# A change to a kernel

A Trainium2 kernel in Tile for eight cores. Each change is traced through the code before it is run; then its result is given, and at the end why.

## The inputs

From the reference program:

~~~python
D_MODEL = 1024
BATCH = 1
SEQ = 1024
DEPTH = 1
ATT_GROUPS = ((128, 1), (512, 4), (2048, 16))
ATT_HEADS_PER_GROUP = 4
ATT_HEADS = ATT_HEADS_PER_GROUP * len(ATT_GROUPS)
ATT_HEAD_DIM = 128
ATT_BLOCK = 128
ATT_W = ATT_HEADS * ATT_HEAD_DIM
ATT_OUT_W = ATT_HEADS_PER_GROUP * ATT_HEAD_DIM
RET_HEADS = 4
RET_QK_DIM = D_MODEL // RET_HEADS
RET_V_DIM = 2 * D_MODEL // RET_HEADS
RET_QK_W = RET_HEADS * RET_QK_DIM
RET_V_W = RET_HEADS * RET_V_DIM
RET_CHUNK = 128
D_FF = 4 * D_MODEL
IN_SPLITS = (ATT_W, ATT_W, ATT_W, RET_QK_W, RET_QK_W, RET_V_W, RET_V_W, D_MODEL, D_MODEL)
IN_W = sum(IN_SPLITS)
EPS = 1e-6
kernel_name = 'hybrid_dilated_attention_retention_block'
_drawn_inputs = setup_float32
def setup_float32(seed: int = 0) -> dict:
    key = jax.random.key(0)
    ks = jax.random.split(key, 14)
    def nrm(k, shape, scale):
        return scale * jax.random.normal(k, shape, jnp.float32)
    return {
        'x': nrm(ks[0], (BATCH, SEQ, D_MODEL), 1.0),
        'norm1_g': 1.0 + nrm(ks[1], (DEPTH, D_MODEL), 0.02),
        'w_in': nrm(ks[2], (DEPTH, D_MODEL, IN_W), D_MODEL ** -0.5),
        'q_norm_g': 1.0 + nrm(ks[3], (DEPTH, ATT_HEADS, ATT_HEAD_DIM), 0.02),
        'k_norm_g': 1.0 + nrm(ks[4], (DEPTH, ATT_HEADS, ATT_HEAD_DIM), 0.02),
        'ret_gn_g': 1.0 + nrm(ks[5], (DEPTH, RET_V_W), 0.02),
        'ret_gn_b': nrm(ks[6], (DEPTH, RET_V_W), 0.02),
        'w_proj_a': nrm(ks[7], (DEPTH, ATT_OUT_W, D_MODEL), ATT_OUT_W ** -0.5),
        'w_proj_b': nrm(ks[8], (DEPTH, RET_V_W, D_MODEL), RET_V_W ** -0.5),
        'w_out': nrm(ks[9], (DEPTH, D_MODEL, D_MODEL), D_MODEL ** -0.5),
        'norm2_g': 1.0 + nrm(ks[10], (DEPTH, D_MODEL), 0.02),
        'w_up': nrm(ks[11], (DEPTH, D_MODEL, D_FF), D_MODEL ** -0.5),
        'w_down': nrm(ks[12], (DEPTH, D_FF, D_MODEL), D_FF ** -0.5),
    }
def setup_float32(seed=0):
    import zlib
    import numpy as np
    out = dict(_drawn_inputs(seed))
    spreads = {}
    factors = {'norm1_g': 3.518,
     'q_norm_g': 8.0,
     'k_norm_g': 8.0,
     'ret_gn_g': 8.0,
     'ret_gn_b': 8.0,
     'norm2_g': 11.417}
    for name, (base, spread) in spreads.items():
        noise = np.random.default_rng([zlib.crc32(name.encode()), seed]).standard_normal(out[name].shape)
        drawn = base * np.exp(spread * noise) if base else spread * noise
        out[name] = jnp.asarray(drawn.astype(out[name].dtype))
    for name, factor in factors.items():
        out[name] = (out[name] * factor).astype(out[name].dtype)
    return out
def setup_inputs():
    return {k: jnp.asarray(v).astype(jnp.bfloat16) for k, v in setup_float32(0).items()}
~~~

## The kernel

This version passes the check below. Parts that the changes do not touch are left out, as marked.

~~~python
import numpy as np
import ml_dtypes
import concourse.bass as bass
from concourse import mybir
BF = mybir.dt.bfloat16
F32 = mybir.dt.float32
ALU = mybir.AluOpType
ACT = mybir.ActivationFunctionType
EPS = 1e-6
P = 128
NEG = -1.0e30
MANUAL = {mybir.EngineType.PE}
LNEXP = "natural_log_exp_and_others"
GROUPS = [list(range(8))]
def input_shard_spec():
    return {"x": (None, ("core_a", "core_b", "hbm"), None)}
def _att_bias():
    i = np.arange(128)[:, None].astype(np.float64)
    j = np.arange(128)[None, :].astype(np.float64)
    out = np.zeros((4, 128, 3, 256), np.float32)
    for p in range(4):
        for g, dil in enumerate((1, 4, 16)):
# ... lines 23 to 33 left out
def _ret_table():
    b = np.arange(128)[:, None].astype(np.float64)
    c = np.arange(1024)[None, :].astype(np.float64)
    out = np.zeros((4, 128, 1024), np.float64)
    for p in range(4):
        lg = np.log(1.0 - 2.0 ** (-5.0 - p))
        d = c - b
        out[p] = np.where(d >= 0, np.exp(lg * np.maximum(d, 0.0)), 0.0) / 16.0
    return out.astype(ml_dtypes.bfloat16)
def _consts():
    eye = np.eye(128, dtype=np.float32)
    E = np.zeros((128, 4, 224), np.float32)
    for r in range(4):
        for i in range(r, 128, 4):
            E[i, r, 96 + (i - r) // 4] = 1.0
    H = np.zeros((128, 516), np.float32)
    for l in range(128):
        H[l, 4 * l + 3] = 1.0
    return np.concatenate([eye, E.reshape(128, 896), H], axis=1).astype(ml_dtypes.bfloat16)
def kernel(tc, ins, outs):
# ... lines 54 to 60 left out
    wup_d = ins["w_up"][0].rearrange("(k p) c -> p k c", p=P)
    wdn_d = ins["w_down"][0].rearrange("(k p) c -> p k c", p=P)
    c_bias = nc.inline_tensor(_att_bias(), name="c_bias")
    c_ret = nc.inline_tensor(_ret_table(), name="c_ret")
    c_mat = nc.inline_tensor(_consts(), name="c_mat")
    pid = nc.partition_id()
    odd = pid % 2
    spid = nc.sync.partition_id()
    pair = nc.sync.snap(spid // 2, min_val=0, max_val=3)
    s_odd = nc.sync.snap(spid % 2, min_val=0, max_val=1)
    s_even = nc.sync.snap(1 - s_odd, min_val=0, max_val=1)
    o_pair = nc.sync.snap(pair & (s_odd * 3), min_val=0, max_val=3)
    e_pair = nc.sync.snap(pair & (s_even * 3), min_val=0, max_val=3)
    gpid = nc.gpsimd.partition_id()
    ppair = nc.gpsimd.snap(gpid // 2, min_val=0, max_val=3)
    vec, act, pe, pool, sp = nc.vector, nc.scalar, nc.tensor, nc.gpsimd, nc.sync
    def bank(ps, tag, dtype=F32, name=None):
        n = 512 if dtype == F32 else 1024
        return ps.tile([P, n], dtype, tag=tag, name=name or tag)
    with tc.sbuf_pool(name="base", bufs=1, side="left") as base, \
            tc.sbuf_pool(name="wlate", bufs=1, side="left") as wl:
        ident = base.tile([P, 128], BF, name="ident")
        ones = base.tile([P, 128], BF, name="ones")
        sr = base.tile([P, 16, 512], BF, name="sr")
        send = sr[:, 0:8, :]
        recv = sr[:, 8:16, :]
        gat = sr[:].rearrange("p (r a) f -> p r (a f)", a=2)
        x_own = base.tile([P, 1024], BF, name="x_own")
        xT_own = base.tile([P, 8, 128], BF, name="xT_own")
        xg_own = base.tile([P, 8, 128], BF, name="xg_own")
        prow = base.tile([16, 128], BF, name="prow")
        pcol = base.tile([P, 16], F32, name="pcol")
        g2T = base.tile([P, 8, 128], BF, name="g2T")
        epst = base.tile([P, 1], F32, name="epst")
        sp.dma_start(out=x_own[:], in_=x)
        act.dma_start(out=ident[:], in_=c_mat[:, 0:128])
        for i, nm in enumerate(("norm1_g", "norm2_g")):
            act.dma_start(out=prow[8 * i:8 * i + 8, :], in_=ins[nm][0].rearrange("(k p) -> k p", p=P))
        vec.memset(ones[:], 1.0)
        vec.memset(epst[:], EPS)
        act.preload_act_table_set(LNEXP)
        wout = wl.tile([P, 8, 1024], BF, name="wout")
        XT = wl.tile([P, 16, 512], BF, name="XT")
        W3 = wl.tile([P, 24, 512], BF, name="W3")
        wup0 = wl.tile([P, 8, 512], BF, name="wup0")
        wup = [wup0[:], W3[:, 0:8, :], W3[:, 8:16, :], W3[:, 16:24, :], XT[:, 0:8, :], XT[:, 8:16, :]]
        xg_all = XT[:].rearrange("p (r a) b -> p r (a b)", a=2)
        xT = XT[:].rearrange("p (r a) (k t) -> p r (a k) t", a=2, k=4)
        wsl = W3[:].rearrange("p a b -> p (a b)").rearrange("p (s k c) -> p s k c", s=12, k=8)
        ret_cols = [(4608 + 128 * i, 256) for i in range(2)] + [(5632 + 128 * i, 256) for i in range(2)] \
            + [(6656 + 128 * i, 512) for i in range(4)] + [(8704 + 128 * i, 512) for i in range(4)]
        att_cols = [(1536 * (n % 2) + 512 * (n // 2), 128) for n in range(6)] + [(3072 + 512 * g, 128) for g in range(3)] \
            + [(10752 + 128 * i, 256) for i in range(2)] + [(8704 + 384, 512)]
        qrow = base.tile([6, 128], BF, name="qrow")
        def load_qk_norm():
            for m, nm in ((1, "k_norm_g"),):
                sp.dma_start(out=qrow[3 * m:3 * m + 3, :],
                             in_=ins[nm][0].rearrange("(g h) d -> g h d", h=4)[:, bass.ds(pair, 1), :].rearrange("g h d -> (g h) d"))
        def load_slice(i):
            (ra, rs_), (aa, as_) = ret_cols[i], att_cols[i]
            col = (s_even * ra + e_pair * rs_ + s_odd * aa + o_pair * as_).with_bounds(max_val=12672)
            return sp.dma_start(out=wsl[:, i, :, :], in_=w_in[:, :, bass.ds(col, 128)])
        for i in range(3):
            load_slice(i)
        load_qk_norm()
        def load_up(i):
            sp.dma_start(out=wup[i], in_=wup_d[:, :, i * 512:(i + 1) * 512])
        right = tc.sbuf_pool(name="wproj", bufs=1, side="right")
        wp = right.__enter__()
        wpa = wp.tile([P, 4, 1024], BF, name="wpa")
        wpb = wp.tile([P, 16, 1024], BF, name="wpb")
        wgb = wp.tile([P, 8, 1024], BF, name="wgb")
        def prefetch():
            sp.dma_start(out=wgb[:], in_=w_in[:, :, 11776:12800])
            sp.dma_start(out=wpa[:], in_=wproja)
            sp.dma_start(out=wpb[:, 0:8, :], in_=wprojb[:, 0:8, :])
            sp.dma_start(out=wpb[:, 8:16, :], in_=wprojb[:, 8:16, :])
            sp.dma_start(out=wout[:], in_=wout_d)
            load_up(0)
        def after(later, earlier):
            tc.add_manual_dep(later.ins, earlier.ins.name,
                              mybir.DependencyInfo(mybir.DependencyClass.Sync, mybir.DependencyReason.DATA), reason="queue order")
        so = base.tile([P, 2], F32, name="so")
        ro = base.tile([P, 1], F32, name="ro")
        with tc.sbuf_pool(name="pre", bufs=1, side="left") as pre_, tc.psum_pool(name="preps", bufs=1) as pps, \
                tc.manual_schedule(engines=MANUAL):
            xn_own = pre_.tile([P, 1024], BF, name="xn_own")
            gBT = pre_.tile([P, 8, 128], BF, name="gBT")
            tg = bank(pps, "tg", BF)
            pe.transpose(tg[:, 0:16], prow[0:16, :], ident[0:16, 0:16])
            vec.tensor_copy(out=pcol[:], in_=tg[:, 0:16])
            vec.tensor_copy(out=gBT[:], in_=pcol[:, 0:8].unsqueeze(2).to_broadcast([P, 8, 128]))
            pool.tensor_copy(out=g2T[:], in_=pcol[:, 8:16].unsqueeze(2).to_broadcast([P, 8, 128]))
            j1 = pre_.tile([P, 512], BF, name="j1")
            j2 = pre_.tile([P, 512], BF, name="j2")
            act.activation(out=j1[:], in_=x_own[:, 0:512], func=ACT.Square, accum_out=so[:, 0:1])
            vec.tensor_tensor_reduce(out=j2[:], in0=x_own[:, 512:1024], in1=x_own[:, 512:1024], scale=1.0 / 1024, scalar=EPS,
                                     op0=ALU.mult, op1=ALU.add, accum_out=so[:, 1:2])
            act.activation(out=ro[:], in_=so[:, 0:1], func=ACT.Ln, scale=1.0 / 1024, bias=so[:, 1:2])
            act.activation(out=ro[:], in_=ro[:], func=ACT.Exp, scale=-0.5)
            tr = bank(pps, "tr", BF)
            for k in range(8):
                pe.transpose(tr[:, k * 128:(k + 1) * 128], x_own[:, k * 128:(k + 1) * 128], ident[:])
            for hk in range(2):
                vec.tensor_scalar(out=xn_own[:, 512 * hk:512 * hk + 512], in0=x_own[:, 512 * hk:512 * hk + 512],
                                  scalar1=ro[:], scalar2=None, op0=ALU.mult)
            for hk in range(2):
                tp = bank(pps, f"tp{hk}", BF)
                for k in range(4):
                    kk = 4 * hk + k
                    pe.transpose(tp[:, k * 128:(k + 1) * 128], xn_own[:, kk * 128:(kk + 1) * 128], ident[:])
                vec.tensor_tensor(out=xg_own[:, 4 * hk:4 * hk + 4, :], in0=tp[:, 0:512].rearrange("p (k t) -> p k t", k=4),
                                  in1=gBT[:, 4 * hk:4 * hk + 4, :], op=ALU.mult)
            act.copy(out=xT_own[:].rearrange("p k t -> p (k t)"), in_=tr[:])
        xg_flat = xg_own[:].rearrange("p k t -> p (k t)")
        with tc.manual_schedule(engines={mybir.EngineType.Pool}), \
                tc.collective(replica_groups=GROUPS, shared_outs=[xg_all], sems=2) as cc:
            incs = [cc.remote_dma_broadcast_einops(xg_all[:, :, 512 * i:512 * i + 512], xg_flat[:, 512 * i:512 * i + 512],
                                                   remote_sem=cc.sems[i], repeat="R p f -> S p R f") for i in range(2)]
            first = pool.dma_start(out=qrow[0:3, :], in_=ins["q_norm_g"][0].rearrange("(g h) d -> g h d", h=4)[:, bass.ds(ppair, 1), :].rearrange("g h d -> (g h) d"))
            for i in range(2):
                cc.wait_inc(cc.sems[i], incs[i], acquire=[xg_all[:, :, 512 * i:512 * i + 512]])
        for i in range(3, 12):
            after(load_slice(i), first)
        lnexp_after, pre_silu = [], []
        def nosync(later, earlier):
            tc.add_manual_dep(later.ins, earlier.ins.name,
                              mybir.DependencyInfo(mybir.DependencyClass.NoSync, mybir.DependencyReason.DATA), reason="table order")
        def rsqrt(dst, src, bias=0.0):
            a = act.activation(out=dst, in_=src, func=ACT.Ln, bias=bias)
            e = act.activation(out=dst, in_=dst, func=ACT.Exp, scale=-0.5)
            pre_silu.append(e)
            for p_ in lnexp_after:
                nosync(a, p_)
        def drive(units, *steps):
            for u in units:
                u()
                for g in steps:
                    next(g, None)
        def drain(g):
            for _ in g:
                pass
        def first_units(units):
            for lo, hi in ((0, 4), (4, 8)):
                for pt, lhs, rhs in units:
                    for k in range(lo, hi):
                        pe.matmul(pt, lhsT=lhs(k), rhs=rhs(k), start=(k == 0), stop=(k == 7))
        def retention():
            with tc.sbuf_pool(name="ret", bufs=1, side="left") as ar, \
                    tc.sbuf_pool(name="rwork", bufs=2, side="left") as wk_, \
                    tc.psum_pool(name="rps", bufs=1) as ps:
                rt = ar.tile([P, 1024], BF, name="rt")
                gnG = ar.tile([P, 512], BF, name="gnG")
                gnB = ar.tile([P, 512], BF, name="gnB")
# ... lines 215 to 218 left out
                qT = ar.tile([P, 2, 1024], BF, name="qT")
                kT = ar.tile([P, 2, 1024], BF, name="kT")
                v = ar.tile([P, 8, 512], BF, name="v")
                sgt = ar.tile([P, 8, 512], BF, name="sgt")
                G2 = ar.tile([P, 8, 512], BF, name="G2")
                sT = [ar.tile([P, (8 - j) * 128], BF, name=f"sT{j}") for j in range(8)]
                class PS:
                    def tile(self, shape, dtype, tag=None, name=None):
                        return ps.tile(shape, dtype, tag=tag, name=name, bufs={"tp": 2, "mm": 3, "o": 3}[tag])
                psx = PS()
                sched = tc.manual_schedule(engines=MANUAL)
                sched.__enter__()
                def run_T(group, split=False):
                    units = []
                    for dst, w, d, h in group:
                        pt = bank(psx, "mm")
                        units.append((pt[:], (lambda k, w=w, d=d: wsl[:, w + d, k, :]), (lambda k, h=h: xT[:, 4 * h:4 * h + 4, k, :])))
                    if split:
                        first_units(units)
                    else:
                        for pt, lhs, rhs in units:
                            for k in range(8):
                                pe.matmul(pt, lhsT=lhs(k), rhs=rhs(k), start=(k == 0), stop=(k == 7))
                    for (pt, _, _), (dst, w, d, h) in zip(units, group):
                        if h == 0:
                            act.copy(out=dst[:, d, h * 512:(h + 1) * 512], in_=pt)
                        else:
                            vec.tensor_copy(out=dst[:, d, h * 512:(h + 1) * 512], in_=pt)
                def proj_v(t):
                    pt = bank(psx, "mm")
                    for k in range(8):
                        pe.matmul(pt[:], lhsT=xT[:, t, k, :], rhs=wsl[:, 4:8, k, :],
                                  start=(k == 0), stop=(k == 7))
                    act.copy(out=v[:, t, :], in_=pt[:])
                silus = []
                for t in range(8):
                    pool.tensor_copy(out=G2[:, t, 384:512], in_=gnB[:, 384:512])
                    pool.tensor_copy(out=sgt[:, t, 384:512], in_=gnG[:, 384:512])
                def proj_g(t):
                    pt = bank(psx, "mm")
                    for k in range(8):
                        pe.matmul(pt[:, 0:384], lhsT=xT[:, t, k, :], rhs=wsl[:, 8:11, k, :],
                                  start=(k == 0), stop=(k == 7))
                    sl = act.activation(out=sgt[:, t, 0:384], in_=pt[:, 0:384], func=ACT.Silu)
                    silus.append(sl)
                    pool.tensor_tensor(out=G2[:, t, 0:384], in0=sgt[:, t, 0:384], in1=gnB[:, 0:384], op=ALU.mult)
                    pool.tensor_tensor(out=sgt[:, t, 0:384], in0=sgt[:, t, 0:384], in1=gnG[:, 0:384], op=ALU.mult)
                def qk(j):
                    for h in range(j // 4, 2):
                        q0 = max(j, 4 * h) * 128
                        n = (h + 1) * 512 - q0
                        pt = bank(psx, "mm")
                        for d in range(2):
                            pe.matmul(pt[:, 0:n], lhsT=kT[:, d, j * 128:(j + 1) * 128], rhs=qT[:, d, q0:q0 + n],
                                      start=(d == 0), stop=(d == 1))
                        o = q0 - j * 128
                        vec.tensor_tensor(out=sT[j][:, o:o + n], in0=pt[:, 0:n], in1=rt[:, o:o + n], op=ALU.mult)
                def av(i):
                    o = bank(psx, "o")
                    for j in range(i + 1):
                        pe.matmul(o[:], lhsT=sT[j][:, (i - j) * 128:(i - j + 1) * 128], rhs=v[:, j, :],
                                  start=(j == 0), stop=(j == i))
                    st = wk_.tile([P, 6], F32, tag="st", name="st")
                    mv = wk_.tile([P, 2], F32, tag="mv", name="mv")
                    rs = wk_.tile([P, 1], F32, tag="rs", name="rs")
                    nm = wk_.tile([P, 1], F32, tag="nm", name="nm")
# ... lines 285 to 288 left out
                    nr = wk_.tile([P, 512], BF, tag="nr", name="nr")
                    act.activation(out=nr[:], in_=o[:], func=ACT.Identity, bias=nm[:], scale=rs[:])
                    t1 = wk_.tile([P, 512], BF, tag="t1", name="t1")
                    vec.tensor_tensor(out=t1[:], in0=nr[:], in1=sgt[:, i, :], op=ALU.mult)
                    t2 = wk_.tile([P, 512], BF, tag="t2", name="t2")
                    vec.tensor_tensor(out=t2[:], in0=t1[:], in1=G2[:, i, :], op=ALU.add)
                    def fin():
                        tp = bank(psx, "tp", BF)
                        for c in range(4):
                            pe.transpose(tp[:, c * 128:(c + 1) * 128], t2[:, c * 128:(c + 1) * 128], ident[:])
                        act.copy(out=send[:, i, :], in_=tp[:, 0:512])
                    return fin
                def avs(chunks):
                    f = []
                    for i in chunks:
                        f.append(av(i))
                        yield
                        if len(f) > (1 if i < 5 else 2):
                            f.pop(0)()
                    for n in f:
                        yield
                        n()
                tu = [(dst, w, d, h) for dst, w in ((qT, 0), (kT, 2)) for d in range(2) for h in range(2)]
                run_T(tu[:3], split=True)
                for u in tu[3:]:
                    run_T([u])
                load_up(1)
                for t in range(8):
                    proj_g(t)
                    qk(t)
                pre = act.preload_act_table_set(LNEXP)
                for si in silus:
                    nosync(pre, si)
                lnexp_after.append(pre)
                g = avs(range(8))
                proj_v(0)
                drive([lambda t=t: proj_v(t) for t in range(1, 8)], g)
                load_up(2)
                drain(g)
# ... lines 328 to 330 left out
        def attention():
            with tc.sbuf_pool(name="att", bufs=1, side="left") as ar, \
                    tc.sbuf_pool(name="awork", bufs=2, side="left") as wk_, \
                    tc.psum_pool(name="aps", bufs=1) as ps:
                bias = ar.tile([P, 3, 256], F32, name="bias")
                cm = ar.tile([P, 1412], BF, name="cm")
# ... lines 337 to 339 left out
                E = cm[:, 0:896].rearrange("p (r c) -> p r c", r=4)
                H = cm[:, 896:1412]
                qT = [ar.tile([P, 1024], BF, name=f"qT{g}") for g in range(3)]
                kT = [ar.tile([P, 1024], BF, name=f"kT{g}") for g in range(3)]
                va = ar.tile([P, 8, 128], BF, name="va")
                vb = ar.tile([P, 8, 256], BF, name="vb")
                xS_t = ar.tile([P, 8, 512], BF, name="xS")
                xS = [a.rearrange("p k (r l) -> p k r l", r=4) for a in (recv, xS_t[:])]
                gqk = ar.tile([P, 6], F32, name="gqk")
                class PS:
                    def tile(self, shape, dtype, tag=None, name=None):
                        return ps.tile(shape, dtype, tag=tag, name=name, bufs={"g": 3, "mm": 3, "o": 1, "den": 1}[tag])
                psx = PS()
                sched = tc.manual_schedule(engines=MANUAL)
                sched.__enter__()
                fins = []
                def proj_qk(units):
                    us = []
                    for h, g, m in units:
                        pt = bank(psx, "mm")
                        us.append((pt[:], (lambda k, g=g, m=m: wsl[:, 2 * g + m, k, :]), (lambda k, h=h: xT[:, 4 * h:4 * h + 4, k, :])))
                    first_units(us)
                    for (pt, _, _), (h, g, m) in zip(us, units):
                        sq = wk_.tile([P, 512], BF, tag="sq", name="sq", bufs=3)
                        act.activation(out=sq[:], in_=pt, func=ACT.Square)
                        def fin(pt=pt, sq=sq, h=h, g=g, m=m):
                            sp_ = bank(psx, "g")
                            pe.matmul(sp_[:], lhsT=ones[:], rhs=sq[:], start=True, stop=True)
                            rr = wk_.tile([P, 512], F32, tag="f", name="rr", bufs=3)
                            act.activation(out=rr[:], in_=sp_[:], func=ACT.Ln, scale=1.0 / 128, bias=epst[:])
                            act.activation(out=rr[:], in_=rr[:], func=ACT.Exp, scale=-0.5)
                            vec.scalar_tensor_tensor(out=(qT, kT)[m][g][:, h * 512:(h + 1) * 512], in0=pt, scalar=gqk[:, 3 * m + g:3 * m + g + 1],
                                                     in1=rr[:], op0=ALU.mult, op1=ALU.mult)
                        fins.append(fin)
                    while len(fins) > 1:
                        fins.pop(0)()
                def tok_s(ap, h, r):
                    return ap[:, h * 512:(h + 1) * 512].rearrange("p (l r) -> p l r", r=4)[:, :, r]
                def proj_va(t):
                    pt = bank(psx, "mm")
                    for k in range(8):
                        pe.matmul(pt[:, 0:128], lhsT=xT[:, t, k, :], rhs=wsl[:, 6, k, :], start=(k == 0), stop=(k == 7))
                    vec.tensor_copy(out=va[:, t, :], in_=pt[:, 0:128])
                def proj_vb(t):
                    pt = bank(psx, "mm")
                    h, r = t // 4, t % 4
                    for k in range(8):
                        pe.matmul(pt[:, 0:256], lhsT=xS[h][:, k, r, :],
                                  rhs=wsl[:, 7:9, k, :], start=(k == 0), stop=(k == 7))
                    vec.tensor_copy(out=vb[:, t, :], in_=pt[:, 0:256])
                def soft(h):
                    mA = wk_.tile([P, 4], BF, tag="mA", name="mA")
                    mB = wk_.tile([P, 4], BF, tag="mB", name="mB")
                    sA, sB = [], []
                    for u in range(4):
# ... lines 395 to 399 left out
                        s = wk_.tile([P, 256], F32, tag=f"sA{u}", name="sA", bufs=1)
# ... lines 401 to 411 left out
                        s = wk_.tile([P, 512], F32, tag=f"sB{u}", name="sB", bufs=1)
# ... lines 413 to 428 left out
                    nM = wk_.tile([P, 8], F32, tag="nM", name="nM")
                    vec.tensor_tensor(out=nM[:, 0:4], in0=pm[:, 0:4], in1=mB[:], op=ALU.max)
                    vec.tensor_tensor(out=nM[:, 4:8], in0=pm[:, 4:8], in1=mA[:], op=ALU.max)
                    nN = wk_.tile([P, 8], F32, tag="nN", name="nN")
# ... lines 433 to 437 left out
                    for u in range(4):
                        s, nA = sA[u]
                        pA = wk_.tile([P, 256], BF, tag="pA", name="pA")
                        act.activation(out=pA[:, 0:nA], in_=s[:, 0:nA], func=ACT.Exp, bias=nN[:, 4 + u:5 + u])
                        s, nB = sB[u]
                        pB = wk_.tile([P, 512], BF, tag="pB", name="pB")
# ... lines 444 to 452 left out
                        pT = wk_.tile([P, 768], BF, tag=f"pT{u}", name="pT", bufs=1)
                        vec.tensor_copy(out=pT[:, 0:n * 128], in_=tp[:, 0:n * 128])
                        pts.append((pT, nA // 128, nB // 128))
                        yield
                    def acc(dst, lhsA, lhsB):
                        for u in range(4):
                            pT, a, _ = pts[u]
# ... lines 460 to 477 left out
                    rc = wk_.tile([P, 512], F32, tag="f", name="rc", bufs=3)
                    act.activation(out=rc[:], in_=dn[:], func=ACT.Ln)
                    act.activation(out=rc[:], in_=rc[:], func=ACT.Exp, scale=-1.0)
                    yield from acc(oT, lambda kb: va[:, kb, :], lambda kt, g: vb[:, kt, g * 128:(g + 1) * 128])
                    vec.tensor_tensor(out=send[:, 4 * h:4 * h + 4, 0:128], in0=oT[:].rearrange("p (s t) -> p s t", s=4),
                                      in1=rc[:].rearrange("p (s t) -> p s t", s=4), op=ALU.mult)
                def gate(h, j):
                    pt = bank(psx, "mm")
                    for k in range(8):
                        pe.matmul(pt[:], lhsT=wsl[:, 9 + j, k, :], rhs=xT[:, 4 * h:4 * h + 4, k, :], start=(k == 0), stop=(k == 7))
                    z = wk_.tile([P, 512], F32, tag="f", name="z", bufs=3)
                    vec.tensor_scalar(out=z[:], in0=pt[:], scalar1=-80.0, scalar2=None, op0=ALU.max)
                    act.activation(out=z[:], in_=z[:], func=ACT.Exp, scale=-1.0)
                    act.activation(out=z[:], in_=z[:], func=ACT.Ln, bias=1.0)
                    dst = send[:, 4 * h:4 * h + 4, 128 + 128 * j:256 + 128 * j]
                    if j < 2:
                        act.activation(out=dst, in_=z[:].rearrange("p (s t) -> p s t", s=4), func=ACT.Exp, scale=-1.0)
                    else:
                        act.activation(out=z[:], in_=z[:], func=ACT.Exp, scale=-1.0)
                        vec.tensor_tensor(out=dst, in0=pt[:].rearrange("p (s t) -> p s t", s=4),
                                          in1=z[:].rearrange("p (s t) -> p s t", s=4), op=ALU.mult)
                def gq_prep():
                    tp = bank(psx, "g", BF)
                    pe.transpose(tp[:, 0:6], qrow[0:6, :], ident[0:6, 0:6])
                    vec.tensor_scalar(out=gqk[:, 0:3], in0=tp[:, 0:3], scalar1=128.0 ** -0.5, scalar2=None, op0=ALU.mult)
                    vec.tensor_copy(out=gqk[:, 3:6], in_=tp[:, 3:6])
                for h in range(2):
                    for k in range(8):
                        pool.tensor_copy(out=xS[h][:, k, :, :].rearrange("p r (R l) -> p R l r", R=4),
                                         in_=xT[:, 4 * h:4 * h + 4, k, :].rearrange("p R (l r) -> p R l r", r=4))
                qu = [(h, n // 2, n % 2) for n in range(6) for h in range(2)]
                gq_prep()
                proj_qk(qu[:3])
                for u in qu[3:]:
                    proj_qk([u])
                load_up(1)
                g0, g1 = soft(0), soft(1)
                proj_vb(0)
                fins.pop(0)()
                next(g0)
                drive([lambda t=t: proj_vb(t) for t in range(1, 4)], g0)
                drive([lambda t=t: (proj_va(2 * t), proj_va(2 * t + 1)) for t in range(2)], g0)
                drive([lambda t=t: proj_vb(t) for t in range(4, 8)], g0)
                drive([lambda t=t: (proj_va(2 * t), proj_va(2 * t + 1)) for t in range(2, 4)], g0, g1)
                load_up(2)
                drive([lambda h=h: gate(h, 0) for h in range(2)], g0, g1)
                gate(0, 1)
                drain(g0)
                drive([lambda h=h, j=j: gate(h, j) for h, j in ((1, 1), (0, 2), (1, 2))], g1)
                drain(g1)
                sched.__exit__(None, None, None)
        ss = base.tile([P, 8], F32, name="ss")
        for role in tc.Switch(odd, 2):
            (retention, attention)[role]()
        with tc.sbuf_pool(name="post", bufs=1, side="left") as po, tc.psum_pool(name="tps", bufs=8) as tps:
            wup += [po.tile([P, 8, 512], BF, name=f"wup{i}")[:] for i in range(6, 8)]
            wd = [po.tile([P, 32, 512], BF, name="wd0")]
            with tc.manual_schedule(engines={mybir.EngineType.Pool}), \
                    tc.collective(replica_groups=GROUPS, shared_outs=[recv], sems=1) as cc:
                (rsem,) = cc.sems
                inc = cc.remote_dma_broadcast_einops(recv, send, remote_sem=rsem, rearrange="R p S f -> S p R f")
                cc.wait_inc(rsem, inc, acquire=[recv])
                late = [pool.dma_start(out=wup[i], in_=wup_d[:, :, i * 512:(i + 1) * 512]) for i in range(3, 7)]
            w7 = sp.dma_start(out=wup[7], in_=wup_d[:, :, 7 * 512:8 * 512])
            after(w7, late[0])
            for i in range(2):
                after(sp.dma_start(out=wd[0][:, 16 * i:16 * i + 16, :], in_=wdn_d[:, 16 * i:16 * i + 16, 0:512]), late[0])
            def q4(ap):
                return ap.rearrange("p (c t) -> p c t", c=4)
            gr = po.tile([P, 4, 128], BF, name="gr")
            sgb = po.tile([P, 8, 128], BF, name="sgb")
            for hb in range(2):
                pt = bank(tps, "t")
                for c in range(4):
                    for k in range(8):
                        ct = 4 * hb + c
                        pe.matmul(pt[:, c * 128:(c + 1) * 128], lhsT=wgb[:, k, ct * 128:(ct + 1) * 128], rhs=xg_own[:, k, :],
                                  start=(k == 0), stop=(k == 7))
                act.activation(out=sgb[:, 4 * hb:4 * hb + 4, :], in_=q4(pt[:]), func=ACT.Sigmoid)
            rpair = recv.rearrange("p (h o) f -> p h o f", o=2)
            vec.tensor_tensor(out=gr[:], in0=rpair[:, :, 0, 384:512], in1=rpair[:, :, 1, 384:512], op=ALU.mult)
            yT = po.tile([P, 8, 128], BF, name="yT")
            for hb in range(2):
                pA, pB = bank(tps, "t"), bank(tps, "t")
                for c in range(4):
                    ct = 4 * hb + c
                    for k in range(4):
                        pe.matmul(pA[:, c * 128:(c + 1) * 128], lhsT=wpa[:, k, ct * 128:(ct + 1) * 128], rhs=recv[:, 2 * k + 1, 0:128],
                                  start=(k == 0), stop=(k == 3))
                t1 = po.tile([P, 4, 128], F32, tag="y1", name="y1")
                for i in range(2):
                    vec.tensor_tensor(out=t1[:, 2 * i:2 * i + 2, :], in0=q4(pA[:])[:, 2 * i:2 * i + 2, :],
                                      in1=recv[:, 2 * (2 * hb + i) + 1, 128:384].rearrange("p (a b) -> p a b", a=2), op=ALU.mult)
                for c in range(4):
                    ct = 4 * hb + c
                    for k in range(16):
                        pe.matmul(pB[:, c * 128:(c + 1) * 128], lhsT=wpb[:, k, ct * 128:(ct + 1) * 128],
                                  rhs=recv[:, 2 * (k // 4), (k % 4) * 128:(k % 4 + 1) * 128] if k % 4 < 3 else gr[:, k // 4, :],
                                  start=(k == 0), stop=(k == 15))
                t2 = po.tile([P, 4, 128], F32, tag="y2", name="y2")
                vec.tensor_tensor(out=t2[:], in0=q4(pB[:]), in1=sgb[:, 4 * hb:4 * hb + 4, :], op=ALU.mult)
                vec.tensor_tensor(out=yT[:, 4 * hb:4 * hb + 4, :], in0=t1[:], in1=t2[:], op=ALU.add)
            right.__exit__(None, None, None)
            with tc.sbuf_pool(name="late", bufs=1, side="right") as la:
                wd.append(la.tile([P, 32, 512], BF, name="wd1"))
                for i in range(2):
                    sp.dma_start(out=wd[1][:, 16 * i:16 * i + 16, :], in_=wdn_d[:, 16 * i:16 * i + 16, 512:1024])
                hT = la.tile([P, 32, 128], BF, name="hT")
                x2T = la.tile([P, 8, 128], BF, name="x2T")
                xg2 = la.tile([P, 8, 128], BF, name="xg2")
# ... lines 588 to 599 left out
                o_sb = la.tile([P, 1024], BF, name="o_sb")
                x2 = la.tile([P, 1024], BF, name="x2")
                sq = la.tile([P, 8, 128], BF, name="sq2")
                rr = la.tile([P, 1], F32, name="rr2")
                mm = la.tile([P, 1], F32, name="mm2")
                act.activation(out=sq[:], in_=x2T[:], func=ACT.Square)
                for ub in range(8):
# ... lines 607 to 612 left out
                    rl = la.tile([P, 512], F32, tag="rl", name="rl", bufs=2)
# ... lines 614 to 636 left out
~~~

## The check

Each version is built for the chip and then run in the instruction-level simulator with its race detector on. The run must end, and the outputs must be finite and agree with the reference within bounds. A version can fail by a data race, a semaphore race, a deadlock, NaN or inf, wrong values, a read of memory that it has not written, or a refusal by the build. The simulator fills memory that was never written with NaN and refuses most reads of bytes that still belong to an earlier tile. Tile gives a tile its slot at its first write; tiles of one tag take their slots in the order in which the code first writes them, while other ready work may be reordered; a deadlock over slots is found when the kernel is built.

## Change 1, to the kernel above

~~~diff
--- before.py
+++ after.py
@@ -71,8 +71,6 @@
     s_even = nc.sync.snap(1 - s_odd, min_val=0, max_val=1)
     o_pair = nc.sync.snap(pair & (s_odd * 3), min_val=0, max_val=3)
     e_pair = nc.sync.snap(pair & (s_even * 3), min_val=0, max_val=3)
-    gpid = nc.gpsimd.partition_id()
-    ppair = nc.gpsimd.snap(gpid // 2, min_val=0, max_val=3)
     vec, act, pe, pool, sp = nc.vector, nc.scalar, nc.tensor, nc.gpsimd, nc.sync
     def bank(ps, tag, dtype=F32, name=None):
         n = 512 if dtype == F32 else 1024
@@ -85,7 +83,9 @@
         send = sr[:, 0:8, :]
         recv = sr[:, 8:16, :]
         gat = sr[:].rearrange("p (r a) f -> p r (a f)", a=2)
-        x_own = base.tile([P, 1024], BF, name="x_own")
+        pre = tc.sbuf_pool(name="pre", bufs=1, side="right")
+        pre_ = pre.__enter__()
+        x_own = pre_.tile([P, 1024], BF, name="x_own")
         xT_own = base.tile([P, 8, 128], BF, name="xT_own")
         xg_own = base.tile([P, 8, 128], BF, name="xg_own")
         prow = base.tile([16, 128], BF, name="prow")
@@ -110,26 +110,21 @@
         ret_cols = [(4608 + 128 * i, 256) for i in range(2)] + [(5632 + 128 * i, 256) for i in range(2)] \
             + [(6656 + 128 * i, 512) for i in range(4)] + [(8704 + 128 * i, 512) for i in range(4)]
         att_cols = [(1536 * (n % 2) + 512 * (n // 2), 128) for n in range(6)] + [(3072 + 512 * g, 128) for g in range(3)] \
-            + [(10752 + 128 * i, 256) for i in range(2)] + [(8704 + 384, 512)]
+            + [(10752 + 128 * i, 256) for i in range(2)]
         qrow = base.tile([6, 128], BF, name="qrow")
         def load_qk_norm():
-            for m, nm in ((1, "k_norm_g"),):
+            for m, nm in ((0, "q_norm_g"), (1, "k_norm_g")):
                 sp.dma_start(out=qrow[3 * m:3 * m + 3, :],
                              in_=ins[nm][0].rearrange("(g h) d -> g h d", h=4)[:, bass.ds(pair, 1), :].rearrange("g h d -> (g h) d"))
         def load_slice(i):
-            (ra, rs_), (aa, as_) = ret_cols[i], att_cols[i]
+            (ra, rs_), (aa, as_) = ret_cols[i], att_cols[min(i, 10)]
             col = (s_even * ra + e_pair * rs_ + s_odd * aa + o_pair * as_).with_bounds(max_val=12672)
             return sp.dma_start(out=wsl[:, i, :, :], in_=w_in[:, :, bass.ds(col, 128)])
-        for i in range(3):
+        load_qk_norm()
+        for i in range(2):
             load_slice(i)
-        load_qk_norm()
         def load_up(i):
             sp.dma_start(out=wup[i], in_=wup_d[:, :, i * 512:(i + 1) * 512])
-        right = tc.sbuf_pool(name="wproj", bufs=1, side="right")
-        wp = right.__enter__()
-        wpa = wp.tile([P, 4, 1024], BF, name="wpa")
-        wpb = wp.tile([P, 16, 1024], BF, name="wpb")
-        wgb = wp.tile([P, 8, 1024], BF, name="wgb")
         def prefetch():
             sp.dma_start(out=wgb[:], in_=w_in[:, :, 11776:12800])
             sp.dma_start(out=wpa[:], in_=wproja)
@@ -140,16 +135,15 @@
         def after(later, earlier):
             tc.add_manual_dep(later.ins, earlier.ins.name,
                               mybir.DependencyInfo(mybir.DependencyClass.Sync, mybir.DependencyReason.DATA), reason="queue order")
+        mark = base.tile([P, 1], F32, name="mark")
         so = base.tile([P, 2], F32, name="so")
         ro = base.tile([P, 1], F32, name="ro")
-        with tc.sbuf_pool(name="pre", bufs=1, side="left") as pre_, tc.psum_pool(name="preps", bufs=1) as pps, \
+        with tc.psum_pool(name="preps", bufs=1) as pps, \
                 tc.manual_schedule(engines=MANUAL):
             xn_own = pre_.tile([P, 1024], BF, name="xn_own")
-            gBT = pre_.tile([P, 8, 128], BF, name="gBT")
             tg = bank(pps, "tg", BF)
             pe.transpose(tg[:, 0:16], prow[0:16, :], ident[0:16, 0:16])
             vec.tensor_copy(out=pcol[:], in_=tg[:, 0:16])
-            vec.tensor_copy(out=gBT[:], in_=pcol[:, 0:8].unsqueeze(2).to_broadcast([P, 8, 128]))
             pool.tensor_copy(out=g2T[:], in_=pcol[:, 8:16].unsqueeze(2).to_broadcast([P, 8, 128]))
             j1 = pre_.tile([P, 512], BF, name="j1")
             j2 = pre_.tile([P, 512], BF, name="j2")
@@ -170,17 +164,23 @@
                     kk = 4 * hk + k
                     pe.transpose(tp[:, k * 128:(k + 1) * 128], xn_own[:, kk * 128:(kk + 1) * 128], ident[:])
                 vec.tensor_tensor(out=xg_own[:, 4 * hk:4 * hk + 4, :], in0=tp[:, 0:512].rearrange("p (k t) -> p k t", k=4),
-                                  in1=gBT[:, 4 * hk:4 * hk + 4, :], op=ALU.mult)
+                                  in1=pcol[:, 4 * hk:4 * hk + 4].unsqueeze(2).to_broadcast([P, 4, 128]), op=ALU.mult)
             act.copy(out=xT_own[:].rearrange("p k t -> p (k t)"), in_=tr[:])
+        pre.__exit__(None, None, None)
+        right = tc.sbuf_pool(name="wproj", bufs=1, side="right")
+        wp = right.__enter__()
+        wpa = wp.tile([P, 4, 1024], BF, name="wpa")
+        wpb = wp.tile([P, 16, 1024], BF, name="wpb")
+        wgb = wp.tile([P, 8, 1024], BF, name="wgb")
         xg_flat = xg_own[:].rearrange("p k t -> p (k t)")
         with tc.manual_schedule(engines={mybir.EngineType.Pool}), \
                 tc.collective(replica_groups=GROUPS, shared_outs=[xg_all], sems=2) as cc:
             incs = [cc.remote_dma_broadcast_einops(xg_all[:, :, 512 * i:512 * i + 512], xg_flat[:, 512 * i:512 * i + 512],
                                                    remote_sem=cc.sems[i], repeat="R p f -> S p R f") for i in range(2)]
-            first = pool.dma_start(out=qrow[0:3, :], in_=ins["q_norm_g"][0].rearrange("(g h) d -> g h d", h=4)[:, bass.ds(ppair, 1), :].rearrange("g h d -> (g h) d"))
+            first = pool.memset(mark[:], 0.0)
             for i in range(2):
                 cc.wait_inc(cc.sems[i], incs[i], acquire=[xg_all[:, :, 512 * i:512 * i + 512]])
-        for i in range(3, 12):
+        for i in range(2, 12):
             after(load_slice(i), first)
         lnexp_after, pre_silu = [], []
         def nosync(later, earlier):
@@ -251,18 +251,14 @@
                                   start=(k == 0), stop=(k == 7))
                     act.copy(out=v[:, t, :], in_=pt[:])
                 silus = []
-                for t in range(8):
-                    pool.tensor_copy(out=G2[:, t, 384:512], in_=gnB[:, 384:512])
-                    pool.tensor_copy(out=sgt[:, t, 384:512], in_=gnG[:, 384:512])
                 def proj_g(t):
                     pt = bank(psx, "mm")
                     for k in range(8):
-                        pe.matmul(pt[:, 0:384], lhsT=xT[:, t, k, :], rhs=wsl[:, 8:11, k, :],
+                        pe.matmul(pt[:], lhsT=xT[:, t, k, :], rhs=wsl[:, 8:12, k, :],
                                   start=(k == 0), stop=(k == 7))
-                    sl = act.activation(out=sgt[:, t, 0:384], in_=pt[:, 0:384], func=ACT.Silu)
-                    silus.append(sl)
-                    pool.tensor_tensor(out=G2[:, t, 0:384], in0=sgt[:, t, 0:384], in1=gnB[:, 0:384], op=ALU.mult)
-                    pool.tensor_tensor(out=sgt[:, t, 0:384], in0=sgt[:, t, 0:384], in1=gnG[:, 0:384], op=ALU.mult)
+                    silus.append(act.activation(out=sgt[:, t, :], in_=pt[:], func=ACT.Silu))
+                    pool.tensor_tensor(out=G2[:, t, :], in0=sgt[:, t, :], in1=gnB[:], op=ALU.mult)
+                    pool.tensor_tensor(out=sgt[:, t, :], in0=sgt[:, t, :], in1=gnG[:], op=ALU.mult)
                 def qk(j):
                     for h in range(j // 4, 2):
                         q0 = max(j, 4 * h) * 128
@@ -309,8 +305,8 @@
                         yield
                         n()
                 tu = [(dst, w, d, h) for dst, w in ((qT, 0), (kT, 2)) for d in range(2) for h in range(2)]
-                run_T(tu[:3], split=True)
-                for u in tu[3:]:
+                run_T(tu[:2], split=True)
+                for u in tu[2:]:
                     run_T([u])
                 load_up(1)
                 for t in range(8):
@@ -352,15 +348,15 @@
                 psx = PS()
                 sched = tc.manual_schedule(engines=MANUAL)
                 sched.__enter__()
-                fins = []
+                fins, tags = [], ["mm", "mm", "mm", "o", "den"] * 3
                 def proj_qk(units):
                     us = []
                     for h, g, m in units:
-                        pt = bank(psx, "mm")
+                        pt = bank(psx, tags.pop(0))
                         us.append((pt[:], (lambda k, g=g, m=m: wsl[:, 2 * g + m, k, :]), (lambda k, h=h: xT[:, 4 * h:4 * h + 4, k, :])))
                     first_units(us)
                     for (pt, _, _), (h, g, m) in zip(us, units):
-                        sq = wk_.tile([P, 512], BF, tag="sq", name="sq", bufs=3)
+                        sq = wk_.tile([P, 512], BF, tag="sq", name="sq", bufs=4)
                         act.activation(out=sq[:], in_=pt, func=ACT.Square)
                         def fin(pt=pt, sq=sq, h=h, g=g, m=m):
                             sp_ = bank(psx, "g")
@@ -371,7 +367,7 @@
                             vec.scalar_tensor_tensor(out=(qT, kT)[m][g][:, h * 512:(h + 1) * 512], in0=pt, scalar=gqk[:, 3 * m + g:3 * m + g + 1],
                                                      in1=rr[:], op0=ALU.mult, op1=ALU.mult)
                         fins.append(fin)
-                    while len(fins) > 1:
+                    while len(fins) > 2:
                         fins.pop(0)()
                 def tok_s(ap, h, r):
                     return ap[:, h * 512:(h + 1) * 512].rearrange("p (l r) -> p l r", r=4)[:, :, r]
@@ -490,28 +486,25 @@
                     act.activation(out=z[:], in_=z[:], func=ACT.Exp, scale=-1.0)
                     act.activation(out=z[:], in_=z[:], func=ACT.Ln, bias=1.0)
                     dst = send[:, 4 * h:4 * h + 4, 128 + 128 * j:256 + 128 * j]
-                    if j < 2:
-                        act.activation(out=dst, in_=z[:].rearrange("p (s t) -> p s t", s=4), func=ACT.Exp, scale=-1.0)
-                    else:
-                        act.activation(out=z[:], in_=z[:], func=ACT.Exp, scale=-1.0)
-                        vec.tensor_tensor(out=dst, in0=pt[:].rearrange("p (s t) -> p s t", s=4),
-                                          in1=z[:].rearrange("p (s t) -> p s t", s=4), op=ALU.mult)
+                    act.activation(out=dst, in_=z[:].rearrange("p (s t) -> p s t", s=4), func=ACT.Exp, scale=-1.0)
                 def gq_prep():
                     tp = bank(psx, "g", BF)
                     pe.transpose(tp[:, 0:6], qrow[0:6, :], ident[0:6, 0:6])
                     vec.tensor_scalar(out=gqk[:, 0:3], in0=tp[:, 0:3], scalar1=128.0 ** -0.5, scalar2=None, op0=ALU.mult)
                     vec.tensor_copy(out=gqk[:, 3:6], in_=tp[:, 3:6])
+                pool.memset(send[:, :, 384:512], 0.0)
                 for h in range(2):
                     for k in range(8):
                         pool.tensor_copy(out=xS[h][:, k, :, :].rearrange("p r (R l) -> p R l r", R=4),
                                          in_=xT[:, 4 * h:4 * h + 4, k, :].rearrange("p R (l r) -> p R l r", r=4))
                 qu = [(h, n // 2, n % 2) for n in range(6) for h in range(2)]
+                proj_qk(qu[:2])
                 gq_prep()
-                proj_qk(qu[:3])
-                for u in qu[3:]:
+                for u in qu[2:]:
                     proj_qk([u])
                 load_up(1)
                 g0, g1 = soft(0), soft(1)
+                fins.pop(0)()
                 proj_vb(0)
                 fins.pop(0)()
                 next(g0)
@@ -523,7 +516,7 @@
                 drive([lambda h=h: gate(h, 0) for h in range(2)], g0, g1)
                 gate(0, 1)
                 drain(g0)
-                drive([lambda h=h, j=j: gate(h, j) for h, j in ((1, 1), (0, 2), (1, 2))], g1)
+                drive([lambda h=h, j=j: gate(h, j) for h, j in ((1, 1),)], g1)
                 drain(g1)
                 sched.__exit__(None, None, None)
         ss = base.tile([P, 8], F32, name="ss")
@@ -544,7 +537,6 @@
                 after(sp.dma_start(out=wd[0][:, 16 * i:16 * i + 16, :], in_=wdn_d[:, 16 * i:16 * i + 16, 0:512]), late[0])
             def q4(ap):
                 return ap.rearrange("p (c t) -> p c t", c=4)
-            gr = po.tile([P, 4, 128], BF, name="gr")
             sgb = po.tile([P, 8, 128], BF, name="sgb")
             for hb in range(2):
                 pt = bank(tps, "t")
@@ -554,8 +546,6 @@
                         pe.matmul(pt[:, c * 128:(c + 1) * 128], lhsT=wgb[:, k, ct * 128:(ct + 1) * 128], rhs=xg_own[:, k, :],
                                   start=(k == 0), stop=(k == 7))
                 act.activation(out=sgb[:, 4 * hb:4 * hb + 4, :], in_=q4(pt[:]), func=ACT.Sigmoid)
-            rpair = recv.rearrange("p (h o) f -> p h o f", o=2)
-            vec.tensor_tensor(out=gr[:], in0=rpair[:, :, 0, 384:512], in1=rpair[:, :, 1, 384:512], op=ALU.mult)
             yT = po.tile([P, 8, 128], BF, name="yT")
             for hb in range(2):
                 pA, pB = bank(tps, "t"), bank(tps, "t")
@@ -572,7 +562,7 @@
                     ct = 4 * hb + c
                     for k in range(16):
                         pe.matmul(pB[:, c * 128:(c + 1) * 128], lhsT=wpb[:, k, ct * 128:(ct + 1) * 128],
-                                  rhs=recv[:, 2 * (k // 4), (k % 4) * 128:(k % 4 + 1) * 128] if k % 4 < 3 else gr[:, k // 4, :],
+                                  rhs=recv[:, 2 * (k // 4), (k % 4) * 128:(k % 4 + 1) * 128],
                                   start=(k == 0), stop=(k == 15))
                 t2 = po.tile([P, 4, 128], F32, tag="y2", name="y2")
                 vec.tensor_tensor(out=t2[:], in0=q4(pB[:]), in1=sgb[:, 4 * hb:4 * hb + 4, :], op=ALU.mult)
~~~

### Trace

**Step 1. Hunks in order.**
- `gpid`/`ppair` go, with their one printed use in the `first` DMA.
- `x_own` moves from `base` to a new right-side pool `pre`.
- `att_cols` shrinks to 11 entries, `load_slice` indexes `min(i, 10)`, and `load_qk_norm` fills `qrow` 0:3 and 3:6 on the SP queue. Two slices load early instead of three, and the `wproj` tiles are declared later.
- `mark` [P,1] is added and `gBT` goes. The multiply reads `pcol` broadcast.
- `pre` closes and `wproj` opens on the right side.
- `first` becomes `pool.memset(mark[:], 0.0)`; slices 2..11 follow it.
- Retention: `proj_g` covers 512 columns and the 384:512 copies go. `run_T` splits 2 units instead of 3.
- Attention: the `pt` tag comes from `tags`, `sq` has 4 slots and two fins stay pending. The j=2 gate goes, `send[:, :, 384:512]` is zeroed, and the start order changes.
- Post: `gr`/`rpair` go, and `recv` is read directly.

**Step 2. Does the removed q-norm DMA leave `qrow` unwritten?** `load_qk_norm` with m=0 writes rows 0:3 and with m=1 rows 3:6, both [3,128], using `pair`, which is snapped on sync like the queue that issues them. `gq_prep` transposes `qrow[0:6, :]`, so all six rows have a writer, and Tile puts the semaphore between DMA and PE. No other printed line reads `ppair`.

**Step 3. Lifetime of `x_own`.** The printed readers are the Square, the `tensor_tensor_reduce`, the eight transposes and the two `tensor_scalar` halves, all before `pre.__exit__`. The residual has its own copy: `act.copy(out=xT_own..., in_=tr[:])` puts transposed x into `base`. Lines 588 to 599 and 614 to 636 are left out, and a late reader of `x_own` there would be a use after close. The tiles `x2T` and `xT_own` suggest a residual in transposed form, but this is not proved by printed code.

**Step 4. Right side reuse and space.** `pre` holds `x_own` 2048, `xn_own` 2048, `j1` 1024 and `j2` 1024 bytes, 6 KiB per partition. It closes before `wproj` takes 8 + 32 + 16 = 56 KiB on the same side. The first writes into `wpa`, `wpb` and `wgb` are the DMAs in `prefetch`, and Tile makes them wait on the releases of the earlier tiles. On the left, attention changes by −2048 (`x_own`) + 1024 (fourth `sq`; `wk_` default 2 is overridden by `bufs=4`) + the small `mark`, a net fall. Retention falls by 2 KiB and post also loses `gr`. The stacks of the two sides are already handled separately: `right.__exit__` runs while the left pool `po` is open.

**Step 5. Is the new `in1` legal?** `in0` is bf16 in PSUM; `in1` is `pcol[:, 4hk:4hk+4].unsqueeze(2).to_broadcast([P, 4, 128])`, fp32 in SBUF, shape [128,4,128], step 0 at the end. The Trainium skill's PSUM page allows one tensor input from PSUM, and here there is exactly one. For hk=0 columns 0:4 are read and for hk=1 columns 4:8, which hold `norm1_g`; columns 8:16 hold `norm2_g`. `pcol` is written whole by `tensor_copy` from `tg`. The values are bf16 exact, so rounding through `gBT` lost nothing and its absence changes nothing.

**Step 6. `first` as a memset.** `mark` is written and never read, so no uninitialised read arises. Pool runs the two broadcast triggers, the memset, then the two `wait_inc`. The memset waits on no slice load, and slices 2..11 wait on the memset by a Sync edge. The graph runs one way: Pool to SP. No remote wait depends on a slice, so a cycle does not form.

**Step 7. Weight slices.** Even cores: i=0..11 still use `ret_cols`, all 12 entries; slices 8..11 are 8704 + 128·(0..3) + 512·pair. The top is 8704+384+1536 = 10624, below 12672. Odd cores: i=10 gives 10752+128 + 256·pair, at most 11648; i=11 loads the same columns into slot 11, which nobody reads on that role. `att_cols[11]` is never indexed.

**Step 8. Retention gate.** `pt[:]` is 512 fp32, one 2 KiB bank. `rhs=wsl[:, 8:12, k, :]` is 4·128 = 512 columns, matching. Silu writes `sgt[:, t, :]`; Pool then writes `G2[:, t, :]` from it, then scales `sgt` in place. The second write follows the first read by Tile's tracking. `gnG` and `gnB` are [P,512]; their loads at 215 to 218 are left out, but the earlier code read both 0:384 and 384:512. In `av`, t2 = nr·silu·gnG + silu·gnB, that is silu·(nr·gnG + gnB) on all 512 columns. Earlier, columns 384:512 got the silu through `gr`; the product is the same function. `run_T(tu[:2], split=True)` uses 2 of 3 "mm" slots.

**Step 9. PSUM slots in `proj_qk`, by hand.** Tags for units 0..11: mm mm mm o den mm mm mm o den mm mm; 15 are available, 12 popped.
- Units 0, 1: mm slots 0, 1; two fins remain. `gq_prep` takes "g" and writes `gqk` before any fin reads it.
- Unit 2: mm slot 2, then fin0. Unit 3: "o", then fin1. Unit 4: "den", then fin2.
- Unit 5: mm slot 0, whose last reader (the vector op of fin0) is already traced. Then fin3 frees "o".
- Unit 8: "o" again, after fin3. Unit 9: "den", after fin4 (popped at unit 6).
- Units 10, 11: mm slots 0 and 1, previously units 5 and 6, closed by fin5 at unit 7 and fin6 at unit 8. The pops at units 10 and 11 are fin8 and fin9, so "o" and "den" are free.

Does PE, in manual order, ever wait on a bank whose release needs a later PE instruction? Each reuse follows the matching fin's matmul by at least one unit, so no. The bank total is 3+3+1+1 = 8, unchanged.

**Step 10. The tail.** Two fins are pending: fin10, then `proj_vb(0)` on mm slot 2 (unit 7, closed by fin7 at unit 9), then fin11. `fins` is then empty, and `next(g0)` first runs soft with every head's q and k traced. "sq": at most three live, four slots. "f": each `rr` is consumed in its own fin.

**Step 11. Fewer gates.** `drive` now advances g1 once instead of three times after `drain(g0)`, and `drain(g1)` finishes the rest. Within `soft`, parts of `acc` are left out, but drain runs it to its end either way, and each gate closes its "mm" slot in its own call. Gates j=0,1 read wsl 9 and 10.

**Step 12. `send`.** Odd cores write 0:128 in soft, 128:256 and 256:384 by the gates, and 384:512 by the memset, for all 8 rows. Without the memset the broadcast would read unwritten bytes; `pool.memset(send[:, :, 384:512], 0.0)` closes that. Pool to SBUF is legal. `recv` odd rows 384:512 are no longer read; even rows give all 512 columns to pB, k%4 = 0..3, matching full silu gating.

**Step 13. Weighing.** No printed line gives a fault. The riskiest new access is `x_own` in a pool that closes early; its printed readers all precede `pre.__exit__(None, None, None)`, and `xT_own` carries the residual. The unseen tail is the remaining doubt. The tag rotation closes by hand, with each fin before the reuse of its bank. The forecast is a pass.

Verdict before the run: it passes the check (chance of passing: 84 in 100).

### Result

The version passed the check.

## Why change 1 passed

A near version read memory that it had not written, or went out of bounds:

~~~text
concourse.bass_interp.WorkerFailure: Worker process crashed during simulation: 6 (exit code 1)
Worker 6 raised RuntimeError: Attempt to read data for sbuf tensor sr_111 (id: 8) accessed memory that's partially uninitialized
~~~

From that version to this one:

~~~diff
--- before.py
+++ after.py
@@ -493,4 +493,5 @@
                     vec.tensor_scalar(out=gqk[:, 0:3], in0=tp[:, 0:3], scalar1=128.0 ** -0.5, scalar2=None, op0=ALU.mult)
                     vec.tensor_copy(out=gqk[:, 3:6], in_=tp[:, 3:6])
+                pool.memset(send[:, :, 384:512], 0.0)
                 for h in range(2):
                     for k in range(8):
~~~

The easiest place to break is `send` on the odd cores. Before the change `gate(h, 2)` wrote `send[:, 4 * h:4 * h + 4, 384:512]`, so all 512 columns had a writer. The change drops that gate. Attention now writes 0:128 at the end of `soft` and 128:384 by gates 0 and 1. Yet `cc.remote_dma_broadcast_einops(recv, send, ...)` still pushes whole rows, so columns 384:512 are read whether or not a receiver uses them.

`pool.memset(send[:, :, 384:512], 0.0)` writes those 128 columns of all 8 rows, and Tile orders it before the push. The near version differs only by that line and stopped with a read of `sr_111` that was "partially uninitialized"; `send` is the first half of `sr`. The message does not name the reading instruction. It is likely the broadcast, because the printed post code reads `recv` rows of odd index only in 0:384; parts of the tail are left out. It says worker 6, and how workers map to cores is not printed. If it means core 6, that core runs `retention`, whose `send[:, i, :]` copies leave no gap.

The deciding rule comes from the check: a version can fail by a read of memory that it has not written, even where no receiver uses the bytes. Even rows now carry the full gate from `proj_g`, so the zeros are never multiplied.

On a chip. No chip run of this version is shown, and a pass in the simulator leaves that open.

The trace in hindsight. The forecast was right. Step 12 decided it: it listed the writers of all 512 columns and said that without the memset the broadcast would read unwritten bytes; the near run shows that unwritten bytes of `sr` are then read, though its message does not name the reader. Step 13 nevertheless ranked `x_own` as the riskiest access.

Step 6 is false in "Pool runs the two broadcast triggers, the memset, then the two `wait_inc`": by default `cc.wait_inc` executes nothing on Pool; later accesses to the `acquire=` buffers wait. Its finding of no cycle stands.

Recounting steps 4, 7, 9 and 10 gives the same sizes, columns, slots and fin order. Step 3 rested on the left-out tail, step 8 on the left-out `gnG` and `gnB` loads, step 11 on left-out parts of `acc`. The pass settles the doubt over a late reader of `x_own` for this run.

To carry over. When a change removes the last writer of part of a buffer that a collective still sends whole, list the remaining writers by column for each role, and check that every byte sent is written, even those no receiver uses.
